# A change to a kernel

A Trainium2 kernel in Tile for eight cores. Each change is traced through the code before it is run; then its result is given, and at the end why.

## The inputs

From the reference program:

~~~python
D_MODEL = 1024
BATCH = 1
SEQ = 1024
DEPTH = 1
D_MIX = D_MODEL
HEAD_DIM = 64
ATTN_WIDTH = D_MIX // 2
CONV_WIDTH = D_MIX - ATTN_WIDTH
N_HEADS = ATTN_WIDTH // HEAD_DIM
N_KV_HEADS = 2
GQA_GROUP = N_HEADS // N_KV_HEADS
KV_WIDTH = N_KV_HEADS * HEAD_DIM
N_CONV_GROUPS = CONV_WIDTH // HEAD_DIM
WINDOW = 128
CONV_K = 3
IN_WIDTH = ATTN_WIDTH + 2 * KV_WIDTH + 3 * CONV_WIDTH
N_KEYS = 128
N_EXPERTS = N_KEYS * N_KEYS
PEER_HEADS = 8
PEER_TOPK = 16
D_KEY = 256
D_HALF = D_KEY // 2
PEER_CHUNK = 128
EPS = 1e-6
NEG = -1e30
kernel_name = "hybrid_swa_sink_shortconv_peer_adaln"
_drawn_inputs = setup_float32
def setup_float32(seed: int = 0) -> dict:
    key = jax.random.key(0)
    ks = jax.random.split(key, 20)
    D = D_MODEL
    f32 = jnp.float32
    return {
        "x": jax.random.normal(ks[0], (BATCH, SEQ, D), f32),
        "c": jax.random.normal(ks[1], (BATCH, D), f32),
        "w_ada": jax.random.normal(ks[2], (D, 6 * D), f32) * D ** -0.5,
        "b_ada": jax.random.normal(ks[3], (6 * D,), f32) * 0.02,
        "norm1_g": 1.0 + 0.02 * jax.random.normal(ks[4], (D,), f32),
        "w_in": jax.random.normal(ks[5], (D, IN_WIDTH), f32) * D ** -0.5,
        "b_in": jax.random.normal(ks[6], (IN_WIDTH,), f32) * 0.02,
        "attn_sinks": jax.random.normal(ks[7], (N_HEADS,), f32) * 0.5,
        "conv_w": jax.random.normal(ks[8], (CONV_K, CONV_WIDTH), f32) * CONV_K ** -0.5,
        "attn_out_g": 1.0 + 0.02 * jax.random.normal(ks[9], (ATTN_WIDTH,), f32),
        "conv_out_g": 1.0 + 0.02 * jax.random.normal(ks[10], (CONV_WIDTH,), f32),
        "w_out": jax.random.normal(ks[11], (D_MIX, D), f32) * D_MIX ** -0.5,
        "b_out": jax.random.normal(ks[12], (D,), f32) * 0.02,
        "norm2_g": 1.0 + 0.02 * jax.random.normal(ks[13], (D,), f32),
        "w_query": jax.random.normal(ks[14], (D, PEER_HEADS * D_KEY), f32) * D ** -0.5,
        "peer_keys1": jax.random.normal(ks[15], (PEER_HEADS, N_KEYS, D_HALF), f32) * D_HALF ** -0.5,
        "peer_keys2": jax.random.normal(ks[16], (PEER_HEADS, N_KEYS, D_HALF), f32) * D_HALF ** -0.5,
        "peer_u": jax.random.normal(ks[17], (N_EXPERTS, D), f32) * D ** -0.5,
        "peer_v": jax.random.normal(ks[18], (N_EXPERTS, D), f32) * PEER_HEADS ** -0.5,
        "final_g": 1.0 + 0.02 * jax.random.normal(ks[19], (D,), f32),
    }
def setup_float32(seed=0):
    import zlib
    import numpy as np
    out = dict(_drawn_inputs(seed))
    spreads = {}
    factors = {'norm1_g': 2.99,
     'b_in': 2.671,
     'attn_sinks': 173.701,
     'attn_out_g': 14.636,
     'conv_out_g': 14.258,
     'b_out': 10.459,
     'norm2_g': 10.682,
     'final_g': 21.519}
    for name, (base, spread) in spreads.items():
        noise = np.random.default_rng([zlib.crc32(name.encode()), seed]).standard_normal(out[name].shape)
        drawn = base * np.exp(spread * noise) if base else spread * noise
        out[name] = __import__('jax').numpy.asarray(drawn.astype(out[name].dtype))
    for name, factor in factors.items():
        out[name] = (out[name] * factor).astype(out[name].dtype)
    return out
def setup_inputs():
    return {k: jnp.asarray(v).astype(jnp.bfloat16) for k, v in setup_float32(0).items()}
~~~

## The kernel

This version passes the check below. Parts that the changes do not touch are left out, as marked.

~~~python
from concourse import mybir
import concourse.bass as bass
BF = mybir.dt.bfloat16
F16 = mybir.dt.float16
F32 = mybir.dt.float32
I32 = mybir.dt.int32
ALU = mybir.AluOpType
ACT = mybir.ActivationFunctionType
AX = mybir.AxisListType
C8 = ("core_a", "core_b", "hbm")
RG = [list(range(8))]
BIG = 1e30
EPS = 1e-6
def input_shard_spec():
    return {
        "w_ada": (None, C8),
        "b_ada": (C8,),
        "w_query": (None, C8),
        "peer_keys1": (C8, None, None),
        "peer_keys2": (C8, None, None),
        "peer_u": (C8, None),
        "peer_v": (C8, None),
    }
class DmaPacer:
    def __init__(self, tc, limit):
        self.tc, self.limit, self.past, self.acked = tc, limit, [], -1
    def __call__(self, eng, out, in_):
# ... lines 28 to 31 left out
        left, i = self.limit - n, len(self.past) - 1
        while i >= 0 and left > 0:
            left -= self.past[i][1]
            i -= 1
# ... lines 36 to 38 left out
        self.past.append((d, n))
        return d
    def after(self, d, other):
        self.tc.add_manual_dep(
            d.ins,
            other.ins.name,
            mybir.DependencyInfo(mybir.DependencyClass.Sync, mybir.DependencyReason.DATA),
            reason="pace",
        )
def kernel(tc, ins, outs):
    nc = tc.nc
    out = outs[0]
    x = ins["x"]
    v, s, g, pe = nc.vector, nc.scalar, nc.gpsimd, nc.tensor
    with (
        tc.sbuf_pool(name="const", bufs=1) as cp,
        tc.sbuf_pool(name="big", bufs=1) as bp_,
        tc.psum_pool(name="ps", bufs=4) as pp,
        tc.manual_schedule(engines={mybir.EngineType.PE, mybir.EngineType.Activation, mybir.EngineType.DVE, mybir.EngineType.Pool, mybir.EngineType.SP}),
    ):
        def pbig(shape, dt=F32):
            return pp.tile(shape, dt, name="pbig", tag="pbig", bufs=4)
        K = 1024
        OFF = dict(
            win=0, xo=36 * K, xp=38 * K, xn=40 * K, hT=44 * K, dgw=161 * K, hall=0, wrecv=16 * K, ya=0,
            wada=48 * K, wout=60 * K, cg=113 * K, bg=116 * K, z=119 * K, ysq=121 * K, yg=123 * K, junk=76 * K, vt=48 * K,
            wq=149 * K, gt=81 * K, prin=149 * K, recv=95 * K, iota16=89 * K, iota128=85 * K, a1=93 * K, a2=101 * K,
            ug=113 * K,
            unat=81 * K, keysn=153 * K, lsend=154 * K, lrecv=155 * K, boutr=171 * K, wsend=149 * K,
            x1T=161 * K, h2T=165 * K, keyT=167 * K, fg=171 * K,
            xT=173 * K, x1=173 * K, dg=177 * K, pr=177 * K, pT=181 * K, qT=185 * K, kT=186 * K, vv=164 * K, mixT=187 * K,
            osq=189 * K, on=191 * K, yc=192 * K, yr=194 * K, x1q=177 * K, xr=179 * K, x1g=183 * K, mg=187 * K, dgb=129 * K,
            qr=36 * K, pk=38 * K, pk2=42 * K, oh0=181 * K, oh1=177 * K,
            t16_0=185 * K, t16_1=185 * K + 512, vl0=186 * K, vl1=186 * K + 512, ii0=187 * K, ii1=187 * K + 512,
            ib0=188 * K, ib1=188 * K + 256, cand=188 * K + 512, cand2=190 * K + 128, t16c=191 * K + 768,
            lists=192 * K + 256, pa0=193 * K, pa1=193 * K + 512, pb0=194 * K, pb1=194 * K + 256, gv=194 * K + 512, lT=195 * K, ltok=156 * K,
            y=181 * K, fjunk=185 * K, yo=187 * K,
        )
        class BP:
            def tile(self, shape, dt, name, bufs=1):
                return bp_.tile(shape, dt, name=name, tag=name, bufs=bufs, offset=OFF[name])
        bp = BP()
        def psm(shape, dt=F32):
            return pp.tile(shape, dt, name="psm", tag="psm", bufs=4)
        def pbig(shape, dt=F32):
            return pp.tile(shape, dt, name="pbig", tag="pbig", bufs=4)
        jmp = cp.tile([128, 128], F32, name="jmp")
        g.iota(jmp[:], pattern=[[1, 128]], base=0, channel_multiplier=-1, allow_small_or_imprecise_dtypes=True)
        epst = cp.tile([128, 1], F32, name="epst")
        g.memset(epst[:], EPS)
        ftab = cp.tile([128, 8], F32, name="ftab")
        g.memset(ftab[:], 0.0)
        g.memset(ftab[:, 0:1], 1.0)
        pid = nc.sync.partition_id()
        rows0 = cp.tile([14, 128], BF, name="rows0")
        s.dma_start(out=rows0[0:8, :], in_=ins["c"][0, :].rearrange("(k p) -> k p", p=128))
        s.dma_start(out=rows0[8:14, :], in_=ins["b_ada"][:].rearrange("(k p) -> k p", p=128))
        s.preload_act_table_set("natural_log_exp_and_others")
        xo = bp.tile([128, 1024], BF, name="xo")
        xp = bp.tile([128, 1024], BF, name="xp")
        nc.sync.dma_start(out=xo[:], in_=x[0, bass.ds(pid * 128, 128), :])
        pace = DmaPacer(tc, 1400 * 1024)
        wada = bp.tile([128, 8, 768], BF, name="wada")
        w_ada_v = ins["w_ada"].rearrange("(k p) n -> p k n", p=128)
        for q in range(4):
            pace(nc.sync, wada[:, 2 * q : 2 * q + 2, :], w_ada_v[:, 2 * q : 2 * q + 2, :])
        pace(nc.sync, xp[:], x[0, bass.ds(((pid + 7) % 8) * 128, 128), :])
        flag = cp.tile([128, 1], F32, name="flag")
        nc.sync.dma_start(out=flag[:], in_=ftab[:, bass.ds(pid, 1)])
        rows = cp.tile([54, 128], BF, name="rows")
        def vrow(r0, n, src):
            g.dma_start(out=rows[r0 : r0 + n, :], in_=src)
        b_in = ins["b_in"]
        vrow(0, 8, ins["norm1_g"][:].rearrange("(k p) -> k p", p=128))
        vrow(16, 4, b_in[0:512].rearrange("(k p) -> k p", p=128))
        vrow(20, 2, b_in[512:768].rearrange("(k p) -> k p", p=128))
        vrow(22, 12, b_in[768:2304].rearrange("(k p) -> k p", p=128))
        vrow(42, 12, ins["conv_w"].rearrange("t (k p) -> (t k) p", p=128))
        vrow(8, 8, ins["norm2_g"][:].rearrange("(k p) -> k p", p=128))
        vrow(34, 4, ins["attn_out_g"][:].rearrange("(k p) -> k p", p=128))
        vrow(38, 4, ins["conv_out_g"][:].rearrange("(k p) -> k p", p=128))
        boutr = bp.tile([1, 1024], BF, name="boutr")
        g.dma_start(out=boutr[:], in_=ins["b_out"][:].rearrange("(o n) -> o n", o=1))
        bv = cp.tile([128, 128], BF, name="bv")
        g.dma_start(out=bv[:], in_=b_in[640:768].partition_broadcast(128))
        sinks = cp.tile([128, 8], BF, name="sinks")
        g.dma_start(out=sinks[:], in_=ins["attn_sinks"][:].partition_broadcast(128))
        win = bp.tile([128, 8, 2304], BF, name="win")
        w_in_v = ins["w_in"].rearrange("(k p) n -> p k n", p=128)
        for q in range(2):
            pace(nc.sync, win[:, 2 * q : 2 * q + 2, 0:512], w_in_v[:, 2 * q : 2 * q + 2, 0:512])
        idb = cp.tile([128, 128], BF, name="idb")
        idh = cp.tile([128, 128], F16, name="idh")
        idf = cp.tile([128, 128], F32, name="idf")
        for t_ in (idb, idh, idf):
            v.tensor_scalar(out=t_[:], in0=jmp[:], scalar1=0.0, scalar2=None, op0=ALU.is_equal)
        onesb = cp.tile([128, 128], BF, name="onesb")
        v.memset(onesb[:], 1.0)
        halfs = cp.tile([128, 128], BF, name="halfs")
# ... lines 138 to 140 left out
        mask = cp.tile([128, 256], BF, name="mask")
        v.tensor_scalar(out=mask[:, 128:256], in0=jmp[:], scalar1=0.0, scalar2=BIG, op0=ALU.is_gt, op1=ALU.mult)
        v.tensor_scalar(out=mask[:, 0:128], in0=jmp[:], scalar1=0.0, scalar2=BIG, op0=ALU.is_le, op1=ALU.mult)
        def rsqrt(out, in_, n, r=slice(0, 128)):
            s.activation(out=out, in_=in_, func=ACT.Ln, scale=1.0 / n, bias=epst[r, 0:1])
            s.activation(out=out, in_=out, func=ACT.Exp, scale=-0.5)
        def keep_warm(n):
            warm = pbig([128, 512])
            for _ in range(n):
                pe.matmul(warm[:], lhsT=idb[:], rhs=mask[:].unsqueeze(1).to_broadcast([128, 2, 256]), start=True, stop=True)
# ... lines 151 to 153 left out
        vc0 = cp.tile([128, 8], F32, name="vc0")
        v.tensor_copy(out=vc0[:], in_=vp0[:, 0:8])
        badab = cp.tile([128, 6], BF, name="badab")
# ... lines 157 to 159 left out
        t1 = cp.tile([128, 8], F32, name="t1")
# ... lines 161 to 163 left out
        sil = cp.tile([128, 8], F16, name="sil")
        v.tensor_tensor(out=sil[:], in0=t1[:], in1=cc, op=ALU.mult)
        ss = cp.tile([128, 2], F32, name="ss")
        rs = cp.tile([128, 2], F32, name="rs")
        xns = []
        def norm_x(i, xt):
            junk = bp.tile([128, 1024], BF, name="junk")
            s.activation(out=junk[:], in_=xt[:], func=ACT.Square, accum_out=ss[:, i : i + 1])
            rsqrt(rs[:, i : i + 1], ss[:, i : i + 1], 1024)
            xn = bp.tile([128, 1024], F16, name="xn", bufs=2)
            v.tensor_scalar(out=xn[:], in0=xt[:], scalar1=rs[:, i : i + 1], scalar2=None, op0=ALU.mult)
            return xn
        hps = [pbig([128, 4, 256], F16) for _ in range(2)]
        def x_transpose(i, xn):
            for k in range(8):
                pe.transpose(hps[k // 4][:, k % 4, 128 * (1 - i) : 256 - 128 * i], xn[:, 128 * k : 128 * k + 128], idh[:])
        aps = psm([128, 6])
        def ada_mm(q):
            if q == 0:
                pe.matmul(aps[:], lhsT=idb[:], rhs=badab[:], start=True, stop=False)
            for k in (2 * q, 2 * q + 1):
                for j in range(6):
                    pe.matmul(aps[:, j : j + 1], lhsT=wada[:, k, 128 * j : 128 * j + 128], rhs=sil[:, k : k + 1], start=False, stop=(k == 7 and j == 5))
# ... lines 187 to 192 left out
        xT = bp.tile([128, 8, 128], BF, name="xT")
# ... lines 194 to 196 left out
        amine = cp.tile([128, 6], F32, name="amine")
        v.tensor_copy(out=amine[:], in_=aps[:])
        ada = cp.tile([128, 8, 6], F32, name="ada")
        with tc.collective(replica_groups=RG, shared_outs=[ada[:]], sems=1) as cc_:
            inc = cc_.remote_dma_broadcast_einops(ada[:], amine[:], remote_sem=cc_.sems[0], repeat="R p k -> S p R k")
            iotab = cp.tile([128, 128], BF, name="iotab")
# ... lines 203 to 218 left out
            vc = cp.tile([128, 54], F32, name="vc")
# ... lines 220 to 223 left out
            dgb = bp.tile([128, 8, 128], BF, name="dgb")
# ... lines 225 to 227 left out
            dgw = bp.tile([128, 12, 128], F16, name="dgw")
            for i in (0, 4, 8, 1, 5, 9, 2, 6, 10, 3, 7, 11):
                g.tensor_scalar(out=dgw[:, i, :], in0=idh[:], scalar1=vc[:, 42 + i : 43 + i], scalar2=None, op0=ALU.mult)
            iotai = cp.tile([128, 4, 128], I32, name="iotai")
            g.iota(iotai[:], pattern=[[0, 4], [1, 128]], base=0, channel_multiplier=0)
            cpos = cp.tile([128, 8, 50], I32, name="cpos")
# ... lines 234 to 238 left out
            g.iota(cpos[:, :, 42:50], pattern=[[0, 8], [16, 8]], base=128, channel_multiplier=0)
            cc_.wait_inc(cc_.sems[0], inc, acquire=[ada[:]])
        adf = ada[:].rearrange("p a b -> p (a b)")
        gs1 = cp.tile([128, 8], F32, name="gs1")
        v.scalar_tensor_tensor(out=gs1[:], in0=adf[:, 8:16], scalar=1.0, in1=vc[:, 0:8], op0=ALU.add, op1=ALU.mult)
        hT = bp.tile([128, 8, 256], F16, name="hT")
# ... lines 245 to 251 left out
        fnot = cp.tile([128, 1], F32, name="fnot")
        v.tensor_scalar(out=fnot[:], in0=flag[:], scalar1=-1.0, scalar2=1.0, op0=ALU.mult, op1=ALU.add)
        v.tensor_scalar(out=hT[:, :, 126:128], in0=hT[:, :, 126:128], scalar1=fnot[:, 0:1], scalar2=None, op0=ALU.mult)
        ones2 = cp.tile([128, 130], BF, name="ones2")
        v.memset(ones2[:], 1.0)
        v.tensor_copy(out=ones2[:, 0:2], in_=fnot[:].to_broadcast([128, 2]))
        fbig = cp.tile([128, 1], F32, name="fbig")
        v.tensor_scalar(out=fbig[:], in0=flag[:], scalar1=BIG, scalar2=None, op0=ALU.mult)
        v.tensor_scalar(out=mask[:, 0:128], in0=mask[:, 0:128], scalar1=fbig[:, 0:1], scalar2=None, op0=ALU.max)
        nsink = cp.tile([128, 8], F32, name="nsink")
        v.tensor_scalar(out=nsink[:], in0=sinks[:], scalar1=-1.0, scalar2=None, op0=ALU.mult)
        wout = bp.tile([128, 8, 1024], BF, name="wout")
# ... lines 264 to 268 left out
        def load_u(n):
            for _ in range(n):
                q = len(unat)
                ut = bp.tile([128, 2, 1024], BF, name="unat", bufs=8)
                pace(nc.sync, ut[:], u_v[:, 2 * q : 2 * q + 2, :])
                unat.append(ut)
        load_u(3)
        wq = bp.tile([128, 8, 256], BF, name="wq")
        pace(nc.sync, wq[:], ins["w_query"].rearrange("(k p) n -> p k n", p=128))
        keysn = bp.tile([128, 2, 128], BF, name="keysn")
# ... lines 279 to 282 left out
        qT = bp.tile([128, 4, 128], F16, name="qT")
# ... lines 284 to 291 left out
        kT = bp.tile([128, 2, 256], F16, name="kT")
        lo, hi = slice(0, 64), slice(64, 128)
# ... lines 294 to 298 left out
        def mask_mm(n):
            sp = pbig([128, 2, 256])
            pe.matmul(sp[:], lhsT=idb[:], rhs=mask[:].unsqueeze(1).to_broadcast([128, 2, 256]), start=True, stop=False)
            banks.append((4 * (n // 2) + n % 2, sp))
# ... lines 303 to 308 left out
        den = cp.tile([128, 8], F32, name="den")
        sk = cp.tile([128, 8], F32, name="sk")
        pr = bp.tile([128, 8, 256], BF, name="pr")
        pT = bp.tile([128, 8, 2, 128], BF, name="pT")
        negm = cp.tile([128, 8], F32, name="negm")
        def softmax(i):
            h0, sp = banks[i]
            hs = slice(h0, h0 + 3, 2)
            v.tensor_reduce(out=negm[:, hs], in_=sp[:], axis=AX.X, op=ALU.min)
            v.tensor_tensor(out=negm[:, hs], in0=negm[:, hs], in1=nsink[:, hs], op=ALU.min)
            for j in range(2):
                h = h0 + 2 * j
                s.activation(out=pr[:, h, :], in_=sp[:, j, :], func=ACT.Exp, scale=-1.0, bias=negm[:, h : h + 1], accum_out=den[:, h : h + 1])
        yc = bp.tile([128, 4, 128], F32, name="yc")
        yg = bp.tile([128, 4, 128], F32, name="yg")
        z = bp.tile([128, 4, 130], F16, name="z")
        def conv_mm(c):
            cu = psm([128, 512])
            for i in range(2):
                w0 = 1280 + 512 * i + 128 * c
                for k in range(8):
                    pe.matmul(cu[:, 130 * i : 130 * i + 130], lhsT=win[:, k, w0 : w0 + 128], rhs=hT[:, k, 126:256], start=(k == 0), stop=False)
                pe.matmul(cu[:, 130 * i : 130 * i + 130], lhsT=dgb[:, 4 * i + c, :], rhs=ones2[:], start=False, stop=True)
            for k in range(8):
                w0 = 768 + 128 * c
                pe.matmul(cu[:, 260:388], lhsT=win[:, k, w0 : w0 + 128], rhs=hT[:, k, 128:256], start=(k == 0), stop=(k == 7))
            return cu
        def conv_bg(c, cu):
            bg = bp.tile([128, 128], F32, name="bg", bufs=4)
            if c < 2:
                v.tensor_scalar(out=bg[:], in0=cu[:, 260:388], scalar1=vc[:, 22 + c : 23 + c], scalar2=None, op0=ALU.add)
            else:
                s.activation(out=bg[:], in_=cu[:, 260:388], func=ACT.Identity, bias=vc[:, 22 + c : 23 + c])
            return bg
        def conv_z(c, cu):
            cg = bp.tile([128, 130], F32, name="cg", bufs=4)
            (v.tensor_copy if c < 2 else s.copy)(out=cg[:], in_=cu[:, 0:130])
            v.tensor_tensor(out=z[:, c, :], in0=cu[:, 130:260], in1=cg[:], op=ALU.mult)
        def conv_taps(c, cu):
            for t in range(3):
                pe.matmul(cu[:, 0:128], lhsT=dgw[:, 4 * t + c, :], rhs=z[:, c, t : t + 128], start=(t == 0), stop=(t == 2))
        def conv_y(c, cu, bg):
            v.tensor_tensor(out=yc[:, c, :], in0=cu[:, 0:128], in1=bg[:], op=ALU.mult)
            g.tensor_scalar(out=yg[:, c, :], in0=yc[:, c, :], scalar1=vc[:, 38 + c : 39 + c], scalar2=None, op0=ALU.mult)
        def p_transpose(i):
            h0 = banks[i][0]
            tp = pbig([128, 2, 2, 128], BF)
            for j in range(2):
                for jj in range(2):
                    pe.transpose(tp[:, j, jj, :], pr[:, h0 + 2 * j, 128 * jj : 128 * jj + 128], idb[:])
            v.tensor_copy(out=pT[:, h0 : h0 + 3 : 2], in_=tp[:])
        def u_turn(e):
            tp = (pbig if e in (3, 4) else psm)([128, 8, 128], BF)
            for k in range(8):
                pe.transpose(tp[:, k, :], unat[e // 2][:, e % 2, 128 * k : 128 * k + 128], idb[:])
            return tp
        def pair_norm(pr2):
            c0 = 2 * pr2
            ysq = bp.tile([128, 2, 128], BF, name="ysq", bufs=2)
            s.activation(out=ysq[:], in_=yc[:, c0 : c0 + 2, :], func=ACT.Square)
            yss = psm([128, 256])
            pe.matmul(yss[:], lhsT=halfs[:], rhs=ysq[:].rearrange("p a b -> p (a b)"), start=True, stop=True)
            return yss
        def pair_out(pr2, yss):
            c0 = 2 * pr2
            yrv = yr[:, c0 : c0 + 2, :].rearrange("p a b -> p (a b)")
            rsqrt(yrv, yss[:], 64)
            v.tensor_tensor(out=mixT[:, 4 + c0 : 6 + c0, :], in0=yg[:, c0 : c0 + 2, :], in1=yr[:, c0 : c0 + 2, :], op=ALU.mult)
        yr = bp.tile([128, 4, 128], F32, name="yr")
        mixT = bp.tile([128, 8, 128], F16, name="mixT")
# ... lines 379 to 399 left out
        vv = bp.tile([128, 2, 128], F16, name="vv")
# ... lines 401 to 405 left out
        for h0, _ in banks:
# ... lines 407 to 414 left out
        den2 = cp.tile([128, 8], F32, name="den2")
        v.scalar_tensor_tensor(out=den2[:], in0=den[:], scalar=64.0 * EPS, in1=den[:], op0=ALU.mult, op1=ALU.mult)
        osq = bp.tile([128, 8, 64], F32, name="osq")
# ... lines 418 to 420 left out
        oss = cp.tile([128, 8], F32, name="oss")
# ... lines 422 to 426 left out
        fac = cp.tile([128, 8], F32, name="fac")
# ... lines 428 to 430 left out
        on = bp.tile([128, 512], F16, name="on")
# ... lines 432 to 436 left out
        def out_phase(ks, first=False, last=False, ds=range(8)):
            for d in ds:
                o_ = mps[d // 4][:, d % 4, :]
                cs = slice(128 * d, 128 * d + 128)
                if first:
                    pe.matmul(o_, lhsT=boutr[0:1, cs], rhs=onesb[0:1, :], start=(d % 4 == 0), stop=False)
                for k in ks:
                    pe.matmul(o_, lhsT=wout[:, k, cs], rhs=mixT[:, k, :], start=False, stop=(last and k == ks[-1] and d % 4 == 3))
        out_phase((), first=True)
        conv_taps(3, cus[3])
        conv_y(3, cus[3], bgs[3])
        out_phase((4, 5))
        onT = psm([128, 4, 128], F16)
        for c in range(4):
            pe.transpose(onT[:, c, :], on[:, 128 * c : 128 * c + 128], idh[:])
        yss1 = pair_norm(1)
        v.tensor_tensor(out=mixT[:, 0:4, :], in0=onT[:], in1=vc[:, 34:38].unsqueeze(2).to_broadcast([128, 4, 128]), op=ALU.mult)
        keep_warm(2)
        pair_out(1, yss1)
        ug = bp.tile([128, 18, 1024], BF, name="ug")
        uT = [ug[:, e + 2, :].rearrange("p (k f) -> p k f", k=8) for e in range(16)]
        def u_transpose(e, eng=None):
            tp = u_turn(e)
            if eng is v:
                v.tensor_copy(out=uT[e], in_=tp[:])
            else:
                s.copy(out=uT[e], in_=tp[:])
        gs2 = cp.tile([128, 8], F32, name="gs2")
        v.scalar_tensor_tensor(out=gs2[:], in0=adf[:, 32:40], scalar=1.0, in1=vc[:, 8:16], op0=ALU.add, op1=ALU.mult)
        x1T = bp.tile([128, 8, 128], F32, name="x1T")
        x1q = bp.tile([128, 8, 128], BF, name="x1q")
        for ds in (range(4), range(4, 8)):
            out_phase((0, 1, 2, 3), ds=ds)
            out_phase((6, 7), last=True, ds=ds)
        mg = bp.tile([128, 2, 128], F32, name="mg")
        for d in range(6):
            v.scalar_tensor_tensor(
                out=x1T[:, d, :], in0=mps[d // 4][:, d % 4, :], scalar=adf[:, 16 + d : 17 + d], in1=xT[:, d, :], op0=ALU.mult, op1=ALU.add)
        s.activation(out=x1q[:, 0:4, :], in_=x1T[:, 0:4, :], func=ACT.Square)
        for d in range(6, 8):
            s.activation(out=mg[:, d - 6, :], in_=mps[1][:, d - 4, :], func=ACT.Copy, scale=adf[:, 16 + d : 17 + d])
        v.tensor_tensor(out=x1T[:, 6:8, :], in0=mg[:], in1=xT[:, 6:8, :], op=ALU.add)
        for d in (4, 6):
            s.activation(out=x1q[:, d : d + 2, :], in_=x1T[:, d : d + 2, :], func=ACT.Square)
        u_t = [u_turn(0), u_turn(1)]
        keyT = bp.tile([128, 2, 128], BF, name="keyT")
        ssp = psm([128, 128])
        for d in range(8):
            pe.matmul(ssp[:], lhsT=onesb[:], rhs=x1q[:, d, :], start=(d == 0), stop=(d == 7))
        u_t += [u_turn(2), u_turn(3), u_turn(4)]
        rsB = cp.tile([128, 128], F32, name="rsB")
        h2T = bp.tile([128, 8, 128], F16, name="h2T")
        x1g = bp.tile([128, 8, 128], F32, name="x1g")
        for d in range(8):
            v.tensor_scalar(out=x1g[:, d, :], in0=x1T[:, d, :], scalar1=gs2[:, d : d + 1], scalar2=None, op0=ALU.mult)
        rsqrt(rsB[:], ssp[:], 1024)
        xr = bp.tile([128, 8, 128], F32, name="xr")
        hall = bp.tile([128, 8, 8, 128], F16, name="hall")
        hall_cc = tc.collective(replica_groups=RG, shared_outs=[hall[:]], sems=1)
        cc_ = hall_cc.__enter__()
        hall_inc = 0
        for q in range(2):
            ds = slice(4 * q, 4 * q + 4)
            for d in (4 * q, 4 * q + 2):
                v.tensor_tensor(
                    out=xr[:, d : d + 2, :], in0=x1g[:, d : d + 2, :], in1=rsB[:].unsqueeze(1).to_broadcast([128, 2, 128]), op=ALU.mult)
            for d in range(4 * q, 4 * q + 4):
                if d % 4 < 2:
                    s.activation(out=h2T[:, d, :], in_=xr[:, d, :], func=ACT.Identity, bias=adf[:, 24 + d : 25 + d])
                else:
                    h2T_done = v.tensor_scalar(out=h2T[:, d, :], in0=xr[:, d, :], scalar1=adf[:, 24 + d : 25 + d], scalar2=None, op0=ALU.add)
            hall_inc += cc_.remote_dma_broadcast_einops(
                hall[:, :, ds, :], h2T[:, ds, :], remote_sem=cc_.sems[0], repeat="R p k t -> S p R k t")
        cc_.wait_inc(cc_.sems[0], hall_inc, acquire=[hall[:]])
        hall_cc.__exit__(None, None, None)
        n_before = len(pace.past)
        load_u(2)
        pace.after(pace.past[n_before][0], h2T_done)
        fg = bp.tile([128, 1024], BF, name="fg")
        pace(nc.sync, fg[:], ins["final_g"][:].partition_broadcast(128))
        vt = bp.tile([128, 16, 1024], BF, name="vt")
        pv_v = ins["peer_v"].rearrange("(k p) n -> p k n", p=128)
        for q in range(8):
            pace(nc.sync, vt[:, 2 * q : 2 * q + 2, :], pv_v[:, 2 * q : 2 * q + 2, :])
        for e in range(5):
            if e % 2:
                s.copy(out=uT[e], in_=u_t[e][:])
            else:
                v.tensor_copy(out=uT[e], in_=u_t[e][:])
        kps = psm([128, 2, 128], BF)
        for i in range(2):
            pe.transpose(kps[:, i, :], keysn[:, i, :], idb[:])
        v.tensor_copy(out=keyT[:], in_=kps[:])
        x1 = bp.tile([128, 8, 128], F32, name="x1")
        for hf in range(2):
            tp = pbig([128, 4, 128])
            for dd in range(4):
                pe.transpose(tp[:, dd, :], x1T[:, 4 * hf + dd, :], idf[:])
            s.copy(out=x1[:, 4 * hf : 4 * hf + 4, :], in_=tp[:])
        t16 = [bp.tile([128, 8, 16], F32, name="t16_%d" % i) for i in range(2)]
        def q_group(hf, i):
            qp = psm([128, 4, 128])
            for k in range(8):
                pe.matmul(
                    qp[:], lhsT=wq[:, k, 128 * i : 128 * i + 128], rhs=hall[:, 4 * hf : 4 * hf + 4, k, :],
                    start=(k == 0), stop=(k == 7))
            qr = bp.tile([128, 4, 128], F16, name="qr", bufs=2)
            s.copy(out=qr[:], in_=qp[:])
            return qr
        def score_group(hf, i, qr):
            sp = psm([128, 4, 128])
            for hh in range(4):
                pe.matmul(sp[:, hh, :], lhsT=qr[:, hh, :], rhs=keyT[:, i, :], start=True, stop=True)
            pk = bp.tile([128, 4, 128], F32, name="pk", bufs=2)
            v.scalar_tensor_tensor(
# ... lines 552 to 554 left out
            pk2 = bp.tile([128, 4, 128], F32, name="pk2", bufs=2)
            hd = range(4)
            tt = [t16[i][:, 4 * hf + hh, :] for hh in hd]
            for hh in hd:
                v.max(out=tt[hh][:, 0:8], in_=pk[:, hh, :])
# ... lines 560 to 564 left out
        def a_block(e):
            for hf in range(2):
                ap_ = pbig([128, 512])
                for k in range(8):
                    pe.matmul(
                        ap_[:], lhsT=uT[e][:, k, :], rhs=hall[:, 4 * hf : 4 * hf + 4, k, :],
                        start=(k == 0), stop=(k == 7),
                    )
                s.activation(out=gel[:, e, 512 * hf : 512 * hf + 512], in_=ap_[:], func=ACT.Gelu)
        dg = bp.tile([128, 8, 128], F16, name="dg")
        for d in range(8):
            v.tensor_scalar(out=dg[:, d, :], in0=idh[:], scalar1=adf[:, 40 + d : 41 + d], scalar2=None, op0=ALU.mult)
        fold = cp.tile([128, 2, 32], BF, name="fold")
        v.memset(fold[:], 0.0)
        with nc.allow_low_precision(reason="one nonzero term"):
            for i in range(2):
                v.tensor_reduce(
                    out=fold[:, i, 16 * i : 16 * i + 16], in_=idf[:].rearrange("p (r t) -> p t r", r=8), axis=AX.X, op=ALU.add)
        for e in range(5, 12):
            u_transpose(e, v if e % 2 == 0 else s)
        g2 = cp.tile([128, 1024], F16, name="g2")
        for hf in range(2):
            tp = pbig([128, 512])
            pe.matmul(tp[:], lhsT=onesb[:], rhs=dg[:, 4 * hf : 4 * hf + 4, :].rearrange("p a b -> p (a b)"), start=True, stop=True)
            s.copy(out=g2[:, 512 * hf : 512 * hf + 512], in_=tp[:])
        qr0 = q_group(0, 0)
        qr1 = q_group(0, 1)
# ... lines 592 to 601 left out
        iota128 = bp.tile([128, 16, 128], BF, name="iota128")
        g.iota(iota128[:], pattern=[[1, 16], [0, 128]], base=0, channel_multiplier=0, allow_small_or_imprecise_dtypes=True)
        iota16 = bp.tile([128, 128, 16], BF, name="iota16")
        g.iota(iota16[:], pattern=[[1, 128], [0, 16]], base=0, channel_multiplier=0, allow_small_or_imprecise_dtypes=True)
        vals, idx = [], []
        for i in range(2):
            vl = bp.tile([128, 8, 16], F32, name="vl%d" % i)
            v.tensor_scalar(out=vl[:].bitcast(I32), in0=t16[i][:].bitcast(I32), scalar1=-128, scalar2=None, op0=ALU.bitwise_and)
            ii = bp.tile([128, 8, 16], I32, name="ii%d" % i)
            v.tensor_scalar(out=ii[:], in0=t16[i][:].bitcast(I32), scalar1=127, scalar2=None, op0=ALU.bitwise_and)
            ib = bp.tile([128, 16, 8], BF, name="ib%d" % i)
# ... lines 613 to 615 left out
        cand = bp.tile([128, 8, 50], F32, name="cand")
        o = 0
        for a in range(8):
            n = nb[a]
            v.tensor_tensor(
                out=cand[:, :, o : o + n], in0=vals[0][:, :, a : a + 1].to_broadcast([128, 8, n]),
                in1=vals[1][:, :, 0:n], op=ALU.add,
            )
            o += n
        v.tensor_tensor(
            out=cand[:, :, 42:50], in0=vals[0][:, :, 8:16], in1=vals[1][:, :, 0:1].to_broadcast([128, 8, 8]), op=ALU.add,
        )
        cdi = cand[:].bitcast(I32)
        v.scalar_tensor_tensor(out=cdi, in0=cdi, scalar=-256, in1=cpos[:], op0=ALU.bitwise_and, op1=ALU.bitwise_or)
        cand2 = bp.tile([128, 8, 50], F32, name="cand2")
        t16c = bp.tile([128, 8, 16], F32, name="t16c")
# ... lines 632 to 637 left out
        lists = bp.tile([128, 3, 128], BF, name="lists")
        ti = t16c[:].rearrange("p h k -> p k h").bitcast(I32)
        for i in range(2):
            pa = bp.tile([128, 16, 8], I32, name="pa%d" % i)
            if i == 0:
                v.tensor_scalar(out=pa[:], in0=ti, scalar1=4, scalar2=15, op0=ALU.logical_shift_right, op1=ALU.bitwise_and)
            else:
                v.tensor_scalar(out=pa[:], in0=ti, scalar1=15, scalar2=None, op0=ALU.bitwise_and)
            pb = bp.tile([128, 128], BF, name="pb%d" % i)
            v.tensor_copy(out=pb[:], in_=pa[:].rearrange("p k h -> p (k h)"))
            oh = bp.tile([128, 16, 128], BF, name="oh%d" % i)
            v.tensor_tensor(out=oh[:], in0=pb[:].unsqueeze(1).to_broadcast([128, 16, 128]), in1=iota128[:], op=ALU.is_equal)
            ohv = oh[:].rearrange("p a (k h) -> p a k h", k=16)
            v.tensor_tensor(out=ohv, in0=ohv, in1=idx[i][:].unsqueeze(2).to_broadcast([128, 16, 16, 8]), op=ALU.mult)
            for n in (8, 4, 2):
                v.tensor_tensor(out=oh[:, 0:n, :], in0=oh[:, 0:n, :], in1=oh[:, n : 2 * n, :], op=ALU.add)
            v.tensor_tensor(out=lists[:, i, :], in0=oh[:, 0, :], in1=oh[:, 1, :], op=ALU.add)
        FIRST = 8
# ... lines 656 to 660 left out
        gv = bp.tile([128, 8, 16], F32, name="gv")
        v.tensor_scalar(out=gv[:].bitcast(I32), in0=t16c[:].bitcast(I32), scalar1=-256, scalar2=None, op0=ALU.bitwise_and)
        gm = cp.tile([128, 8, 1], F32, name="gm")
        v.tensor_copy(out=gm[:], in_=gv[:, :, 0:1])
        v.tensor_tensor(out=gv[:], in0=gv[:], in1=gm[:].to_broadcast([128, 8, 16]), op=ALU.subtract)
        s.activation(out=gv[:], in_=gv[:], func=ACT.Exp)
        gsum = cp.tile([128, 8], F32, name="gsum")
        v.tensor_reduce(out=gsum[:], in_=gv[:], axis=AX.X, op=ALU.add)
        v.reciprocal(out=gsum[:], in_=gsum[:])
        v.tensor_tensor(
            out=lists[:, 2, :].rearrange("p (k h) -> p h k", h=8), in0=gv[:],
            in1=gsum[:].unsqueeze(2).to_broadcast([128, 8, 16]), op=ALU.mult,
        )
        lsend = bp.tile([128, 8, 3, 16], BF, name="lsend")
        v.tensor_copy(out=lsend[:], in_=lists[:].rearrange("p i (k r) -> p r i k", k=16))
        lrecv = bp.tile([128, 8, 3, 16], BF, name="lrecv")
        with tc.collective(replica_groups=RG, shared_outs=[lrecv[:]], sems=1) as cc_:
            inc = cc_.remote_dma_broadcast_einops(
                lrecv[:].rearrange("p r i k -> p r (i k)"), lsend[:].rearrange("p r i k -> p r (i k)"),
                remote_sem=cc_.sems[0], rearrange="R p S a -> S p R a")
            cc_.wait_inc(cc_.sems[0], inc, acquire=[lrecv[:]])
        a_block(6)
        wrecv = bp.tile([128, 8, 8, 16, 16], BF, name="wrecv")
        def one_hots(p):
            a1 = bp.tile([128, 128, 16], BF, name="a1", bufs=2)
            a2 = bp.tile([128, 128, 16], BF, name="a2", bufs=2)
            sel = [lT[:, i, 16 * p : 16 * p + 16].unsqueeze(1).to_broadcast([128, 128, 16]) for i in range(3)]
            v.tensor_tensor(out=a1[:], in0=sel[0], in1=iota16[:], op=ALU.is_equal)
            v.tensor_tensor(out=a2[:], in0=sel[1], in1=iota16[:], op=ALU.is_equal)
            v.tensor_tensor(out=a1[:], in0=sel[2], in1=a1[:], op=ALU.mult)
            return a1, a2
        ohs = []
        wincs = []
        with tc.collective(replica_groups=RG, shared_outs=[wrecv[:, p] for p in range(8)], sems=8) as cc_:
            def w_piece(p):
                a1, a2 = ohs[p]
                ws = bp.tile([128, 128, 16], BF, name="wsend", bufs=3)
                for t4 in range(4):
                    wp = psm([128, 4, 128])
                    for t in range(4):
                        tt = 4 * t4 + t
                        pe.matmul(wp[:, t, :], lhsT=a2[:, :, tt], rhs=a1[:, :, tt], start=True, stop=True)
                    s.copy(out=ws[:, :, 4 * t4 : 4 * t4 + 4], in_=wp[:].rearrange("p t i -> p i t"))
                wincs.append(cc_.remote_dma_broadcast_einops(
                    wrecv[:, p], ws[:], remote_sem=cc_.sems[p], rearrange="R p (S a) t -> S p R a t"))
            a_block(7)
            ltok = bp.tile([128, 3, 128], BF, name="ltok")
            v.tensor_copy(out=ltok[:].rearrange("p i (h k) -> p h i k", h=8), in_=lrecv[:])
            lps = psm([128, 3, 128], BF)
            for i in range(3):
                pe.transpose(lps[:, i, :], ltok[:, i, :], idb[:])
            lT = bp.tile([128, 3, 128], BF, name="lT")
            v.tensor_copy(out=lT[:], in_=lps[:])
            ohs.append(one_hots(0))
            for e in range(FIRST, 16):
                a_block(e)
                p = e - FIRST
                if p < 7:
                    ohs.append(one_hots(p + 1))
                w_piece(p)
            for p in range(8):
                cc_.wait_inc(cc_.sems[p], wincs[p], acquire=[wrecv[:, p]])
        recv = bp.tile([128, 8, 1024], BF, name="recv")
        y = bp.tile([128, 1024], F32, name="y")
        fjunk = bp.tile([128, 1024], BF, name="fjunk")
        yo = bp.tile([128, 1024], BF, name="yo")
        fs = cp.tile([128, 2], F32, name="fs")
        fr = cp.tile([128, 1], F32, name="fr")
        ya = bp.tile([128, 8, 1024], BF, name="ya")
        x1f = x1[:].rearrange("p a b -> p (a b)")
        s.preload_act_table_set("natural_log_exp_and_others")
        out_v = out[0].rearrange("(r p) n -> p r n", p=128)
        def gate_mul(p, parts=((0, 16),)):
            gt = bp.tile([128, 16, 8, 16], BF, name="gt", bufs=3)
            for a, b in parts:
                v.tensor_tensor(
                    out=gt[:, a:b], in0=gel.rearrange("p e (r t) -> p e r t", r=8)[:, a:b, :, 16 * p : 16 * p + 16],
                    in1=wrecv[:, p].rearrange("p r a t -> p a r t")[:, a:b], op=ALU.mult,
                )
            return gt
        rincs = {}
        sums = {}
        with tc.collective(
            replica_groups=RG, shared_outs=[recv[:, p] for p in range(8)] + [ya[32 * q : 32 * q + 32] for q in range(4)], sems=13,
        ) as cc_:
            def send(p, key, cs):
                rincs[key] = cc_.remote_dma_broadcast_einops(
                    recv[:, p, cs], prs[p][:, cs], remote_sem=cc_.sems[key], rearrange="R (S a) n -> S (R a) n")
            def mm2(p, gt):
                pr_ = bp.tile([128, 1024], BF, name="prin", bufs=3)
                prs[p] = pr_
                for hf in range(2):
                    op_ = pbig([128, 512])
                    for e in range(16):
                        pe.matmul(
                            op_[:], lhsT=gt[:, e].rearrange("p r t -> p (r t)"), rhs=vt[:, e, 512 * hf : 512 * hf + 512],
                            start=(e == 0), stop=(e == 15),
                        )
                    cs = slice(512 * hf, 512 * hf + 512)
                    v.tensor_tensor(out=pr_[:, cs], in0=op_[:], in1=g2[:, cs], op=ALU.mult)
                    if p == 7:
                        send(7, 7 + hf, cs)
                if p < 7:
                    send(p, p, slice(0, 1024))
            def add_up(p):
                q = p // 2
                r = slice(32 * q, 32 * q + 32)
                if p % 2 == 0:
                    sums[q] = [psm([128, 512]) for _ in range(2)]
                if p < 7:
                    cc_.wait_inc(cc_.sems[p], rincs[p], acquire=[recv[:, p]])
                for hf in range(2):
                    cs = slice(512 * hf, 512 * hf + 512)
                    if p == 7:
                        cc_.wait_inc(cc_.sems[7 + hf], rincs[7 + hf], acquire=[recv[:, 7, cs]])
                    pe.matmul(sums[q][hf][r, :], lhsT=fold[:, p % 2, :], rhs=recv[:, p, cs], start=(p % 2 == 0), stop=(p % 2 == 1))
            def final(q):
                r = slice(32 * q, 32 * q + 32)
                for hf in range(2):
                    cs = slice(512 * hf, 512 * hf + 512)
                    v.tensor_tensor(out=y[r, cs], in0=sums[q][hf][r, :], in1=x1f[r, cs], op=ALU.add)
                    s.activation(out=fjunk[r, cs], in_=y[r, cs], func=ACT.Square, accum_out=fs[r, hf : hf + 1])
                v.tensor_tensor(out=fs[r, 0:1], in0=fs[r, 0:1], in1=fs[r, 1:2], op=ALU.add)
                rsqrt(fr[r], fs[r, 0:1], 1024, r)
                v.scalar_tensor_tensor(out=yo[r], in0=y[r], scalar=fr[r, 0:1], in1=fg[r], op0=ALU.mult, op1=ALU.mult)
                inc = cc_.remote_dma_broadcast_einops(ya[r], yo[r], remote_sem=cc_.sems[9 + q], repeat="R p n -> S p R n")
                cc_.wait_inc(cc_.sems[9 + q], inc, acquire=[ya[r]])
                nc.sync.dma_start(out=out_v[r], in_=ya[r])
            prs = {}
            gts = [gate_mul(0, ((0, 15), (15, 16))), gate_mul(1)]
            for p in range(8):
                if p < 6:
                    gts.append(gate_mul(p + 2))
                mm2(p, gts[p])
                if p:
                    add_up(p - 1)
                    if p % 2 == 0:
                        final(p // 2 - 1)
            add_up(7)
            final(3)
~~~

## The check

Each version is built for the chip and then run in the instruction-level simulator with its race detector on. The run must end, and the outputs must be finite and agree with the reference within bounds. A version can fail by a data race, a semaphore race, a deadlock, NaN or inf, wrong values, a read of memory that it has not written, or a refusal by the build. The simulator fills memory that was never written with NaN and refuses most reads of bytes that still belong to an earlier tile. Tile gives a tile its slot at its first write; tiles of one tag take their slots in the order in which the code first writes them, while other ready work may be reordered; a deadlock over slots is found when the kernel is built. The race detector takes semaphore waits and drains, with what follows from them, as order. Queue order serves between TensorE's matmuls and transposes, except in the row-tile case below; on another engine it does not order a compute instruction's write after an earlier compute instruction's read, whatever the distance. It also counts as data races, when nothing orders them, two engines on one PSUM bank and 32-partition quadrant, reads included; two matmuls from different row tiles of one tiling mode into one bank and quadrant; and two Pool instructions in which different Q7 cores both read or both write the same 16 partitions, the cores being counted from each operand's start partition. A wait on an engine's compute instruction covers its earlier compute instructions. Most reads of SBUF or PSUM bytes last written under another tensor's name are refused, padding included.

## Change 1, to the kernel above

~~~diff
--- before.py
+++ after.py
@@ -54,6 +54,7 @@
         tc.sbuf_pool(name="const", bufs=1) as cp,
         tc.sbuf_pool(name="big", bufs=1) as bp_,
         tc.psum_pool(name="ps", bufs=4) as pp,
+        tc.tile_pool(name="dram", bufs=1, space=bass.MemoryType.DRAM) as dp,
         tc.manual_schedule(engines={mybir.EngineType.PE, mybir.EngineType.Activation, mybir.EngineType.DVE, mybir.EngineType.Pool, mybir.EngineType.SP}),
     ):
         def pbig(shape, dt=F32):
@@ -65,7 +66,7 @@
             wq=149 * K, gt=81 * K, prin=149 * K, recv=95 * K, iota16=89 * K, iota128=85 * K, a1=93 * K, a2=101 * K,
             ug=113 * K,
             unat=81 * K, keysn=153 * K, lsend=154 * K, lrecv=155 * K, boutr=171 * K, wsend=149 * K,
-            x1T=161 * K, h2T=165 * K, keyT=167 * K, fg=171 * K,
+            x1T=161 * K, h2T=165 * K, keyT=167 * K, fg=171 * K + 512, x1r=167 * K + 512,
             xT=173 * K, x1=173 * K, dg=177 * K, pr=177 * K, pT=181 * K, qT=185 * K, kT=186 * K, vv=164 * K, mixT=187 * K,
             osq=189 * K, on=191 * K, yc=192 * K, yr=194 * K, x1q=177 * K, xr=179 * K, x1g=183 * K, mg=187 * K, dgb=129 * K,
             qr=36 * K, pk=38 * K, pk2=42 * K, oh0=181 * K, oh1=177 * K,
@@ -512,8 +513,9 @@
         n_before = len(pace.past)
         load_u(2)
         pace.after(pace.past[n_before][0], h2T_done)
-        fg = bp.tile([128, 1024], BF, name="fg")
-        pace(nc.sync, fg[:], ins["final_g"][:].partition_broadcast(128))
+        fg = bp.tile([128, 256], BF, name="fg")
+        for c in range(4):
+            nc.sync.dma_start(out=fg[c::4, :], in_=ins["final_g"][256 * c : 256 * c + 256].partition_broadcast(32))
         vt = bp.tile([128, 16, 1024], BF, name="vt")
         pv_v = ins["peer_v"].rearrange("(k p) n -> p k n", p=128)
         for q in range(8):
@@ -533,6 +535,13 @@
             for dd in range(4):
                 pe.transpose(tp[:, dd, :], x1T[:, 4 * hf + dd, :], idf[:])
             s.copy(out=x1[:, 4 * hf : 4 * hf + 4, :], in_=tp[:])
+        x1d = dp.tile([128, 1024], F32, name="x1d")
+        nc.sync.dma_start(out=x1d[:], in_=x1[:].rearrange("p a b -> p (a b)"))
+        x1r = bp.tile([128, 4, 256], F32, name="x1r")
+        for par in range(2):
+            nc.sync.dma_start(
+                out=x1r[64 * par : 64 * par + 64],
+                in_=x1d[:].rearrange("(q s a) (c n) -> s (a c) q n", q=4, s=2, c=4)[par])
         t16 = [bp.tile([128, 8, 16], F32, name="t16_%d" % i) for i in range(2)]
         def q_group(hf, i):
             qp = psm([128, 4, 128])
@@ -574,12 +583,16 @@
         dg = bp.tile([128, 8, 128], F16, name="dg")
         for d in range(8):
             v.tensor_scalar(out=dg[:, d, :], in0=idh[:], scalar1=adf[:, 40 + d : 41 + d], scalar2=None, op0=ALU.mult)
-        fold = cp.tile([128, 2, 32], BF, name="fold")
+        fold = cp.tile([128, 4, 64], BF, name="fold")
         v.memset(fold[:], 0.0)
+        same = cp.tile([128, 128], F32, name="same")
+        grp = cp.tile([128, 32], F32, name="grp")
         with nc.allow_low_precision(reason="one nonzero term"):
-            for i in range(2):
+            for c in range(4):
                 v.tensor_reduce(
-                    out=fold[:, i, 16 * i : 16 * i + 16], in_=idf[:].rearrange("p (r t) -> p t r", r=8), axis=AX.X, op=ALU.add)
+                    out=fold[:, c, c::4], in_=idf[:].rearrange("p (r t) -> p t r", r=8), axis=AX.X, op=ALU.add)
+        v.tensor_reduce(out=grp[:], in_=idf[:].rearrange("p (g c) -> p g c", c=4), axis=AX.X, op=ALU.add)
+        v.tensor_copy(out=same[:].rearrange("p (g c) -> p g c", c=4), in_=grp[:].unsqueeze(2).to_broadcast([128, 32, 4]))
         for e in range(5, 12):
             u_transpose(e, v if e % 2 == 0 else s)
         g2 = cp.tile([128, 1024], F16, name="g2")
@@ -721,15 +734,14 @@
             for p in range(8):
                 cc_.wait_inc(cc_.sems[p], wincs[p], acquire=[wrecv[:, p]])
         recv = bp.tile([128, 8, 1024], BF, name="recv")
-        y = bp.tile([128, 1024], F32, name="y")
-        fjunk = bp.tile([128, 1024], BF, name="fjunk")
-        yo = bp.tile([128, 1024], BF, name="yo")
-        fs = cp.tile([128, 2], F32, name="fs")
+        y = bp.tile([128, 256], F32, name="y")
+        fjunk = bp.tile([128, 256], BF, name="fjunk")
+        yo = bp.tile([128, 256], BF, name="yo")
+        fs = cp.tile([128, 1], F32, name="fs")
         fr = cp.tile([128, 1], F32, name="fr")
-        ya = bp.tile([128, 8, 1024], BF, name="ya")
-        x1f = x1[:].rearrange("p a b -> p (a b)")
+        ya = bp.tile([128, 4, 8, 256], BF, name="ya")
         s.preload_act_table_set("natural_log_exp_and_others")
-        out_v = out[0].rearrange("(r p) n -> p r n", p=128)
+        out_v = out[0].rearrange("(r q p) (c n) -> q (p c) r n", q=4, p=32, c=4)
         def gate_mul(p, parts=((0, 16),)):
             gt = bp.tile([128, 16, 8, 16], BF, name="gt", bufs=3)
             for a, b in parts:
@@ -741,60 +753,58 @@
         rincs = {}
         sums = {}
         with tc.collective(
-            replica_groups=RG, shared_outs=[recv[:, p] for p in range(8)] + [ya[32 * q : 32 * q + 32] for q in range(4)], sems=13,
+            replica_groups=RG, shared_outs=[recv[:, p] for p in range(8)] + [ya[:]], sems=15,
         ) as cc_:
-            def send(p, key, cs):
-                rincs[key] = cc_.remote_dma_broadcast_einops(
-                    recv[:, p, cs], prs[p][:, cs], remote_sem=cc_.sems[key], rearrange="R (S a) n -> S (R a) n")
-            def mm2(p, gt):
+            def pieces(p):
+                return ((0, 512), (512, 768), (768, 1024)) if p == 7 else ((0, 512), (512, 1024))
+            def mm2(p, gt, between):
                 pr_ = bp.tile([128, 1024], BF, name="prin", bufs=3)
-                prs[p] = pr_
-                for hf in range(2):
+                for i, (a, b) in enumerate(pieces(p)):
                     op_ = pbig([128, 512])
                     for e in range(16):
                         pe.matmul(
-                            op_[:], lhsT=gt[:, e].rearrange("p r t -> p (r t)"), rhs=vt[:, e, 512 * hf : 512 * hf + 512],
+                            op_[:, 0 : b - a], lhsT=gt[:, e].rearrange("p r t -> p (r t)"), rhs=vt[:, e, a:b],
                             start=(e == 0), stop=(e == 15),
                         )
-                    cs = slice(512 * hf, 512 * hf + 512)
-                    v.tensor_tensor(out=pr_[:, cs], in0=op_[:], in1=g2[:, cs], op=ALU.mult)
-                    if p == 7:
-                        send(7, 7 + hf, cs)
-                if p < 7:
-                    send(p, p, slice(0, 1024))
+                    v.tensor_tensor(out=pr_[:, a:b], in0=op_[:, 0 : b - a], in1=g2[:, a:b], op=ALU.mult)
+                    if p == 7 or i == 1:
+                        lo = a if p == 7 else 0
+                        key = p + i if p == 7 else p
+                        rincs[key] = (lo, b, cc_.remote_dma_broadcast_einops(
+                            recv[:, p, lo:b], pr_[:, lo:b], remote_sem=cc_.sems[key], rearrange="R (S a) n -> S (R a) n"))
+                    if i == 0:
+                        between()
             def add_up(p):
-                q = p // 2
-                r = slice(32 * q, 32 * q + 32)
                 if p % 2 == 0:
-                    sums[q] = [psm([128, 512]) for _ in range(2)]
-                if p < 7:
-                    cc_.wait_inc(cc_.sems[p], rincs[p], acquire=[recv[:, p]])
-                for hf in range(2):
-                    cs = slice(512 * hf, 512 * hf + 512)
-                    if p == 7:
-                        cc_.wait_inc(cc_.sems[7 + hf], rincs[7 + hf], acquire=[recv[:, 7, cs]])
-                    pe.matmul(sums[q][hf][r, :], lhsT=fold[:, p % 2, :], rhs=recv[:, p, cs], start=(p % 2 == 0), stop=(p % 2 == 1))
-            def final(q):
-                r = slice(32 * q, 32 * q + 32)
-                for hf in range(2):
-                    cs = slice(512 * hf, 512 * hf + 512)
-                    v.tensor_tensor(out=y[r, cs], in0=sums[q][hf][r, :], in1=x1f[r, cs], op=ALU.add)
-                    s.activation(out=fjunk[r, cs], in_=y[r, cs], func=ACT.Square, accum_out=fs[r, hf : hf + 1])
-                v.tensor_tensor(out=fs[r, 0:1], in0=fs[r, 0:1], in1=fs[r, 1:2], op=ALU.add)
-                rsqrt(fr[r], fs[r, 0:1], 1024, r)
+                    sums[p // 2] = psm([128, 256])
+                r = slice(64 * (p % 2), 64 * (p % 2) + 64)
+                for key in (7, 8, 9) if p == 7 else (p,):
+                    a, b, inc = rincs[key]
+                    cc_.wait_inc(cc_.sems[key], inc, acquire=[recv[:, p, a:b]])
+                    for c in range(a // 256, b // 256):
+                        pe.matmul(
+                            sums[p // 2][r, :], lhsT=fold[:, c, :], rhs=recv[:, p, 256 * c : 256 * c + 256], start=(c == 0), stop=(c == 3))
+            def final(q, key, r=slice(0, 128)):
+                v.tensor_tensor(out=y[r], in0=sums[q][r, :], in1=x1r[r, q, :], op=ALU.add)
+                s.activation(out=fjunk[r], in_=y[r], func=ACT.Square, accum_out=fs[r])
+                tot = psm([128, 1])
+                pe.matmul(tot[r], lhsT=same[r, r], rhs=fs[r], start=True, stop=True)
+                rsqrt(fr[r], tot[r], 1024, r)
                 v.scalar_tensor_tensor(out=yo[r], in0=y[r], scalar=fr[r, 0:1], in1=fg[r], op0=ALU.mult, op1=ALU.mult)
-                inc = cc_.remote_dma_broadcast_einops(ya[r], yo[r], remote_sem=cc_.sems[9 + q], repeat="R p n -> S p R n")
-                cc_.wait_inc(cc_.sems[9 + q], inc, acquire=[ya[r]])
-                nc.sync.dma_start(out=out_v[r], in_=ya[r])
-            prs = {}
+                inc = cc_.remote_dma_broadcast_einops(ya[r, q], yo[r], remote_sem=cc_.sems[key], repeat="R p n -> S p R n")
+                cc_.wait_inc(cc_.sems[key], inc, acquire=[ya[r, q]])
+                nc.sync.dma_start(out=out_v[q, r], in_=ya[r, q])
+            def behind(p):
+                if p:
+                    add_up(p - 1)
+                if p == 7:
+                    final(3, 13, slice(0, 64))
+                elif p and p % 2 == 0:
+                    final(p // 2 - 1, 9 + p // 2)
             gts = [gate_mul(0, ((0, 15), (15, 16))), gate_mul(1)]
             for p in range(8):
                 if p < 6:
                     gts.append(gate_mul(p + 2))
-                mm2(p, gts[p])
-                if p:
-                    add_up(p - 1)
-                    if p % 2 == 0:
-                        final(p // 2 - 1)
+                mm2(p, gts[p], lambda: behind(p))
             add_up(7)
-            final(3)
+            final(3, 14, slice(64, 128))
~~~

### Trace

**1. Hunks.**
- Pools: a DRAM pool `dp` is added.
- Offsets: `fg` moves to 171.5K and `x1r` is new at 167.5K.
- `fg` becomes [128, 256], filled by four strided-partition DMAs outside `pace`.
- `x1d` (DRAM) and `x1r` (SBUF): one DMA out, two DMAs back.
- `fold` becomes [128, 4, 64]. `same` and `grp` are new const tiles.
- `y`, `fjunk`, `yo` shrink to 256 columns, `fs` to one column, `ya` becomes [128, 4, 8, 256], and `out_v` is regrouped.
- Tail: `mm2` takes pieces and a callback, `add_up` writes 64-row halves, `final` gains a matmul `tot`, semaphores go 13 to 15, `ya[:]` is one shared output.

**2. Byte ranges of the moved tiles.** `keyT` is 2·128·2 = 512 bytes, 167K to 167.5K. `x1r` is 4·256·4 = 4096 bytes, 167.5K to 171.5K. `fg` is 512 bytes, 171.5K to 172K. `x1` begins at 173K and `h2T` ends at 167K. The only earlier printed tenant is `boutr`, 171K to 173K, last read in `out_phase((), first=True)`. Both new writers come much later in the code, and a tile there waits for the old tenant's accessors. `ya` is 4·8·256·2 = 16K, 0 to 16K, just below `wrecv` at 16K.

**3. Const pool, in bytes.** Does it still fit? The `big` pool's top is `lT`, 195K + 768 = 200448. With 208 KiB = 212992, about 12544 remain. Printed const tiles, rounded to 32 bytes: `jmp` to `sinks` 1408; `idb`, `idh`, `idf` 1024; `onesb`, `halfs` 512; `mask` 512; `vc0` to `amine` 224; `ada` 192; `iotab` 256; `vc` 224; `iotai` 2048; `cpos` 1600; `gs1`, `fnot` 64; `ones2` 288; `fbig`, `nsink` 64; `den`, `sk`, `negm`, `den2`, `oss`, `fac`, `gs2` 224; `rsB` 512; old `fold` 128; `g2` 2048; `gm`, `gsum`, `fs`, `fr` 128. Sum 11456. The change adds 384 (`fold`) + 512 (`same`) + 128 (`grp`) = 1024, giving 12480. That leaves 64 bytes. Left-out lines could hold another const tile, and the Trainium skill's SBUF page gives the usable size only as approximately 208 KiB. The printed total fits; this stays a real risk.

**4. `fg` rows.** `fg[c::4, :]` has 32 partitions, 256 columns, matching `partition_broadcast(32)` of columns 256c to 256c+255. Row 4j+c gets block c, and c = 0..3 covers all 128 rows. The partition step lies in dim 0 of a DMA. The Trainium skill's DMA page warns about later dims stepping partitions; there are none. `pace.past` loses one entry, but `n_before` is taken before `load_u(2)`, so its index still names that load.

**5. `x1d` and `x1r`.** `x1[:]` is written whole by the two ACT copies before the store; the store covers all 128×1024 of `x1d`. The loads read `(q s a) (c n) -> s (a c) q n`: a steps 1024, c steps 256 with count 4, so (a c) is one dim of 64 with step 256. Shape per `par` is [64, 4, 256], equal to `x1r[64*par : 64*par+64]`. DMAs on one queue do not order a read after a write; here store and load name the same DRAM tile, so Tile puts a semaphore wait between them. SP stalls for `x1`, which needs only PE and ACT work on `x1T`; the printed loads needed by that work were issued earlier.

**6. `fold`, `same`.** `fold[:, c, c::4]` is 16 columns; the reduce of `p t r` over r gives 16. So fold[p, c, 4t+c] = 1 when p mod 16 = t. The bf16 reduces stand inside `allow_low_precision`; `grp` is F32. `same[p, j]` = 1 when p//4 = j//4. Each byte is written before use: `memset` then four column sets, `tensor_copy` over all of `same`.

**7. Row meaning.** After the rearrange, `recv` partition is 16R+a. `add_up(p)` writes rows 64(p%2)+4a+c with column block c. Token is 16p+a = 32q+16s+a, s = p%2, the same as `x1r` row 64s+4a+c at q. `out_v`'s `(p c)` with p = 16s+a gives 64s+4a+c too, and `fg` row mod 4 is c. The four-row sum through `same` is the whole 1024-column sum of squares, matching `1024` in `rsqrt`.

**8. Keys.** For p = 0..6 the key is p, range 0 to 1024. For p = 7, i = 0, 1, 2 give keys 7, 8, 9 with ranges (0,512), (512,768), (768,1024), so c runs 0–1, 2, 3. `final` uses 9+p//2 at p = 2, 4, 6: 10, 11, 12; then 13 and 14. That is 0..14, fifteen semaphores, each with one send and one wait. At p = 7 the callback's `add_up(6)` uses `rincs[6]`, already set. `lambda: behind(p)` runs within its own trip, so p is not stale.

**9. Cross-core waits.** Trip p = 1: piece 0, then `add_up(0)`, then piece 1 and send 1. Trip 4: `add_up(3)`, `final(1, 11)`, then piece 1. Trip 7: `add_up(6)`, `final(3, 13, 0:64)`, then keys 8 and 9. Every wait inside the callback needs only sends that every core issues earlier in its own program, so even a blocking queue closes no cycle.

**10. PSUM slots and banks.** First writes of `psm`: sums[0], tot, sums[1], tot, sums[2], tot, sums[3], tot, tot. With four slots each new tile replaces one whose readers come earlier. Do the two halves of `sums[q]` spoil each other? Rows 0–63 are quadrants 0–1, rows 64–127 quadrants 2–3. The Trainium skill's PSUM page limits `first_mm` clearing to the written quadrants, and each half's chain ends at c = 3. For q = 3, DVE reads rows 0–63 while PE may later write rows 64–127: different quadrants, and Tile serializes a same-bank pair anyway.

**11. Matmul `tot`.** For rows 64:128, `same[r, r]` and `fs[r]` start at partition 64 and the output at 64, so the tile position agrees with all operands. Half 0 lies in row tile 0 and half 1 in row tile 64; their outputs are different quadrants, so the row-tile collision does not arise. Both operands are F32, N = 1. ACT reads `tot` in `rsqrt`, legal for PSUM. DVE's `y` takes one PSUM input and one SBUF input.

**12. Reused rows of `yo`, `y`, `fs`.** Formerly each q owned its rows; now `final(1)` overwrites the rows of `final(0)`. `fs` is read by PE, `yo` by the remote send; can the DVE write overtake that send? These are recorded accesses to one tile, so the write gets a WAR wait. `prin` with three buffers over eight tiles relies on the same tracking. How the send's local read completes lies within the builder; nothing printed hides it.

**13. `ya[:]` as a shared output.** The waits acquire `ya[r, q]`: full rows for q = 0..2, both halves for q = 3, covering the whole. Acquiring a sub-slice of a listed output matches `recv[:, 7, cs]` under `recv[:, p]`. Shapes for the store are [n, 8, 256] on both sides.

**14. Weighing.** No certain fault emerged. The riskiest new access is the `x1d` round trip, closed by Tile's dependency on the one DRAM tile; next is `yo` reuse. The main unclosed doubt is the const pool margin of 64 bytes, which would be a build refusal. The forecast is that the version passes.

Verdict before the run: it passes the check (chance of passing: 75 in 100).

### Result

The version was refused by the build.

~~~text
ValueError: Not enough space for pool "big" with 196 kb per partition, max_allocated=0 in MemoryType.SB. There was 195.65625 kb per partition left
Pool allocated at kernel.py:67
~~~

## Trying a fix

Step 3 feared the space but took `lT` as the top of `big`. The top is `yr`: 194K plus 4·128·4 = 2048 bytes, so 196K, the message's 196 kb or 200704 bytes. What is left beside the const pool is 195.65625 kb, 200352 bytes. The shortfall is 352 bytes. The change set it off with 1024 more const bytes: 384 for `fold`, 512 for `same`, 128 for `grp`. A repair must take at least 352 bytes from const without raising the top of `big`. Moving `same` takes 512. Only `boutr`, 171K to 173K, covers 172K to 172.5K; its last reads, in `out_phase((), first=True)`, precede the write of `same`, and the new `fg` ends at 172K. `grp` and `fold` may then stay; no other printed pool grows in SBUF.

~~~diff
--- before.py
+++ after.py
@@ -67,5 +67,5 @@
             ug=113 * K,
             unat=81 * K, keysn=153 * K, lsend=154 * K, lrecv=155 * K, boutr=171 * K, wsend=149 * K,
-            x1T=161 * K, h2T=165 * K, keyT=167 * K, fg=171 * K + 512, x1r=167 * K + 512,
+            x1T=161 * K, h2T=165 * K, keyT=167 * K, fg=171 * K + 512, x1r=167 * K + 512, same=172 * K,
             xT=173 * K, x1=173 * K, dg=177 * K, pr=177 * K, pT=181 * K, qT=185 * K, kT=186 * K, vv=164 * K, mixT=187 * K,
             osq=189 * K, on=191 * K, yc=192 * K, yr=194 * K, x1q=177 * K, xr=179 * K, x1g=183 * K, mg=187 * K, dgb=129 * K,
@@ -586,5 +586,5 @@
         fold = cp.tile([128, 4, 64], BF, name="fold")
         v.memset(fold[:], 0.0)
-        same = cp.tile([128, 128], F32, name="same")
+        same = bp.tile([128, 128], F32, name="same")
         grp = cp.tile([128, 32], F32, name="grp")
         with nc.allow_low_precision(reason="one nonzero term"):
~~~

Const shrinks by 512 bytes, so 200864 are left for the 200704 of `big`, a margin of 160. `same` adds one wait of DVE on the last reads of `boutr`, which come long before, so no cycle arises. It stays live to the last `tot` matmul, and no later printed tile uses 172K to 173K. The remaining risk lies in what the refusal hid: the `x1d` round trip, the half-height matmuls and the fifteen semaphores. It likely passes. Chance of passing: 77 in 100.

The patched version passed the check.

The run confirms that the move of `same` makes the pools fit, and that the `x1d` round trip and the fifteen semaphores pass; it was not run on a chip. The patch cures the fault and gives up nothing of the change; `same` only waits for `boutr`. "A repair must take at least 352 bytes from const" is false: lowering the ends of both `yr` and `lT` would serve too.

## Why change 1 failed

A pool placed by fixed offsets is as large as the highest end of any of its tiles, and that size must fit in what the const pool leaves, as the message shows. Before the change 201376 bytes were left, 672 more than "big" takes, and that margin alone protected these lines. The 1024 bytes of new const tiles use it up.

On a chip. The build refuses this version, so no program exists and nothing reaches a chip.

The trace in hindsight. Step 3 went wrong where it states "The `big` pool's top is `lT`, 195K + 768 = 200448" and leaves about 12544 bytes for const. The ends of the other high offsets were not computed, and `yr` ends 256 bytes higher.

With the right top and the same 212992 limit, 12288 remain for const. The step's own printed totals were 11456 before the change and 12480 after it: the first fits, the second exceeds by 192. The refusal was therefore within reach from printed lines, although step 3 had only an approximate value for the limit itself. "The printed total fits" in that step is false for the same reason.

Step 14 then carried forward "the const pool margin of 64 bytes" as a doubt and ranked it below a pass, when the margin was negative.

Step 9 speaks of waits that a core executes. `cc_.wait_inc` by default executes nothing and holds later uses of the acquired buffers, so its no-cycle argument should rest on those uses. The patched version passed, so nothing there was at fault in the check.

To carry over. When a change adds const tiles beside a pool laid out by hand-set offsets, compute offset plus bytes (times the buffers) for every tile that could reach the top, not only the one with the highest offset, and compare the highest end with the space left.
